# A change to a kernel

A Trainium2 kernel in Tile. Each change is traced through the code before it is run; then its result is given, and at the end why.

## The inputs

From the reference program:

~~~python
D_MODEL = 1024
BATCH = 1
SEQ = 512
DEPTH = 1
HEAD_DIM = 64
ATTN_HEADS = 8
DILATION_GROUPS = ((128, 1), (512, 4), (2048, 16))
N_GROUPS = len(DILATION_GROUPS)
ATTN_WIDTH = ATTN_HEADS * HEAD_DIM
QKV_WIDTH = N_GROUPS * ATTN_WIDTH
BLOCK = 128
ROPE_THETA = 10000.0
NEG_INF = -1e30
SSM_GROUP = 16
SSM_GROUPS = 32
SSM_WIDTH = SSM_GROUP * SSM_GROUPS
SSM_STATE = 64
DT_MIN = 1e-3
DT_MAX = 1e-1
N_BRANCH = 2
IN_WIDTH = 3 * QKV_WIDTH + SSM_WIDTH + N_BRANCH * D_MODEL
D_FF = -(-(8 * D_MODEL) // (3 * 256)) * 256
DN_ALPHA = (2.0 * DEPTH) ** 0.25
DN_BETA = (8.0 * DEPTH) ** -0.25
LN_EPS = 1e-5
kernel_name = "dilated_attn_s5_gated_hybrid_deepnorm"
~~~

The reference program's inputs, by name, type and shape:

~~~text
x: float32 [1, 512, 1024]
w_in: float32 [1, 1024, 7168]
b_gate: float32 [1, 2, 1024]
w_attn_br: float32 [1, 512, 1024]
w_ssm_br: float32 [1, 512, 1024]
w_out: float32 [1, 1024, 1024]
ssm_a_re: float32 [1, 32, 64]
ssm_a_im: float32 [1, 32, 64]
ssm_log_dt: float32 [1, 32]
ssm_b_re: float32 [1, 32, 64, 16]
ssm_b_im: float32 [1, 32, 64, 16]
ssm_c_re: float32 [1, 32, 16, 64]
ssm_c_im: float32 [1, 32, 16, 64]
ssm_d: float32 [1, 512]
w_glu: float32 [1, 512, 1024]
ln1_g: float32 [1, 1024]
ln1_b: float32 [1, 1024]
w_ff_gate: float32 [1, 1024, 2816]
w_ff_up: float32 [1, 1024, 2816]
w_ff_down: float32 [1, 2816, 1024]
ln2_g: float32 [1, 1024]
ln2_b: float32 [1, 1024]
~~~

## The kernel

This version passes the check below. Parts that the changes do not touch are left out, as marked.

~~~python
import math
from collections import deque
from contextlib import ExitStack
import numpy as np
import concourse.bass as bass
import concourse.tile as tile
from concourse import mybir
F32 = mybir.dt.float32
F32R = mybir.dt.float32r
I32 = mybir.dt.int32
AF = mybir.ActivationFunctionType
ALU = mybir.AluOpType
P = 128
S = 512
D = 1024
KT = D // P
NTT = S // P
DFF = 2816
NFF = DFF // P
NH = 8
NPAIR = 4
NG = 32
NGP = 16
ALPHA = 2.0 ** 0.25
EPS = 1e-5
RND = 12582912.0
NEG = -1e30
STEPS = [(which, 0, un, c) for which, uns in (("u", range(2)), ("v", range(2)), ("g", range(6)), ("k", range(2)), ("q", range(2)))
# ... lines 29 to 32 left out
N_GLU = len(STEPS)
N_BR = N_GLU + 4
N_OUT = N_BR + 8
N_FF = N_OUT + 8
NPLAIN = 2
N_DOWN = N_FF + 2 * NPLAIN
NLAST = 4
SCORES = [[30, 33.5, 37, 40, 43.5], [43.5, 48.5, 51.5, 53, 55.5]]
WEIGHTS = [[32, 35.5, 38.5, 42], [45, 50, 52.5, 54]]
TOKENS = np.arange(S).reshape(128, 4).T.reshape(-1)
def by_phase(z):
    return z.rearrange("p (r c) -> p r c", r=4)
def as_phases(z):
    return z.rearrange("p (c r) -> p r c", r=4)
class Later:
    def __init__(self, eng):
        self.eng, self.ops = eng, deque()
    def __getattr__(self, name):
        fn = getattr(self.eng, name)
        return lambda *a, **k: self.ops.append((fn, a, k))
    def take(self, n):
        while n > 0 and self.ops:
            fn, a, k = self.ops.popleft()
            fn(*a, **k)
            n -= 1
    def take_work(self, cols):
        while cols > 0 and self.ops:
            cols -= 100 + math.prod(self.ops[0][1][0].shape[1:])
            self.take(1)
    def take_from(self, other, n):
        for _ in range(n):
            self.ops.append(other.ops.popleft())
    def interleave(self, *others):
        sizes = [len(o.ops) for o in others]
        while any(o.ops for o in others):
            o = max(((len(o.ops) / max(s, 1), -j) for j, (o, s) in enumerate(zip(others, sizes))))
            self.ops.append(others[-o[1]].ops.popleft())
class Weights:
    def __init__(self, nc, pool, split):
        self.nc, self.split_to = nc, split
        self.units, self.raw, self.views = [], {}, {}
        self.free = deque((pool, n) for n in range(3))
        self.held = deque()
        self.pool = pool
        self.n_dma = self.n_split = 0
        self.first_job, self.jobs, self.first_loads, self.after = None, deque(), deque(), None
    def add(self, src, k, slot=None):
        self.units.append((src, k, slot))
    def load(self):
        m = self.n_dma
        if m == len(self.units):
            return
        if self.first_loads and 2 * m == self.first_job:
            self.first_loads.popleft()()
            return
        self.n_dma += 1
        self.raw[m] = self.pool.tile([P, 2048], F32, tag="wraw", name=f"raw{m}", bufs=2)
        self.nc.sync.dma_start(self.raw[m], self.units[m][0])
    def take_slot(self, n):
        pool, j = self.free.popleft()
        self.held.append((pool, j))
        hi = pool.tile([P, 1024], F32R, tag=f"whi{j}", name=f"whi{j}_{n}", bufs=1)
        lo = pool.tile([P, 1024], F32R, tag=f"wlo{j}", name=f"wlo{j}_{n}", bufs=1)
        return hi, lo
    def put(self, n, hi, lo):
        k = self.units[n // 2][1]
        self.views[n] = tuple(z.rearrange("p (k c) -> p k c", k=k) for z in (hi, lo))
    def split(self):
# ... lines 101 to 109 left out
        slot = self.units[m][2]
# ... lines 111 to 117 left out
        if u == 1:
            del self.raw[m]
            self.load()
    def flush(self):
        if self.after:
            self.after()
            self.after = None
    def release(self):
        self.free.append(self.held.popleft())
        self.split()
def emit(ctx, tc, i, out):
    nc = tc.nc
    pe, dve, act, pool, sp = nc.tensor, nc.vector, nc.scalar, nc.gpsimd, nc.sync
    cp = ctx.enter_context(tc.tile_pool(name="cp", bufs=1))
    wp = ctx.enter_context(tc.tile_pool(name="wp", bufs=1))
    ap_ = ctx.enter_context(tc.tile_pool(name="ap_", bufs=4))
    ps = ctx.enter_context(tc.tile_pool(name="ps", bufs=1, space=bass.MemoryType.PSUM))
    dr = ctx.enter_context(tc.tile_pool(name="dr", bufs=1, space=bass.MemoryType.DRAM))
    def bank(n, name):
        return ps.tile([P, 512], F32, tag=f"b{n}", name=name)
    def ring(*ns):
        state = [0]
        def nxt(name):
            state[0] += 1
            return bank(ns[(state[0] - 1) % len(ns)], name)
        return nxt
    dense, scores, turned, outs = ring(0, 1, 2), ring(3, 4), ring(5, 6), ring(7)
    pairs_, heads = ring(6, 7, 4, 5), ring(3, 4, 5, 6)
    def split(hi, lo, src, scale=None):
        if scale is None:
            act.copy(hi, src)
            dve.tensor_tensor(lo, src, hi.bitcast(F32), op=ALU.subtract)
        else:
            act.mul(hi, src, scale)
            dve.scalar_tensor_tensor(lo, src, scale, hi.bitcast(F32), op0=ALU.mult, op1=ALU.subtract)
    def mm3(dst, a, b, first, last):
        pe.matmul(dst, a[0], b[0], start=first, stop=False)
        pe.matmul(dst, a[0], b[1], start=False, stop=False)
        pe.matmul(dst, a[1], b[0], start=False, stop=last)
    def act_pair(name):
        hi = [ap_.tile([P, 4, 512], F32R, tag="act", name=f"{name}_hi{j}") for j in range(2)]
        lo = [ap_.tile([P, 4, 512], F32R, tag="act", name=f"{name}_lo{j}") for j in range(2)]
        return hi, lo
    def kslice(pair, k, cols=slice(None)):
        return pair[0][k // 4][:, k % 4, cols], pair[1][k // 4][:, k % 4, cols]
    pa = ctx.enter_context(tc.tile_pool(name="pa", bufs=1))
    pa_ctx = ExitStack()
    pr = pa_ctx.enter_context(tc.tile_pool(name="pr", bufs=1))
    at = pa_ctx.enter_context(tc.tile_pool(name="at", bufs=2))
    sa = pa_ctx.enter_context(tc.tile_pool(name="sa", bufs=1))
    pw = cp.tile([P, 2, NGP, 5], F32, name="pw")
    a32 = cp.tile([P, 2, NGP, 5], F32, name="a32")
    e1 = cp.tile([P, 2, NGP], F32, name="e1")
    ident = cp.tile([P, P], F32, name="ident")
    def big(n, name, dt=F32):
        return pa.tile([P, 2048], dt, tag=f"big{n}", name=name)
    def gat(n, name, dt=F32):
        return pa.tile([P, 2048], dt, tag=f"gat{n}", name=name)
    def home(n, name, dt=F32):
        return gat(n[1:], name, dt) if isinstance(n, str) else big(n, name, dt)
# ... lines 178 to 201 left out
    warm = at.tile([P, 512], F32, tag="un", name="warm", bufs=4)
    wact = sa.tile([P, 1], F32, name="wact")
# ... lines 204 to 206 left out
    small = sa.tile([P, 3, NGP], F32, name="small")
    def load_xw(queue, k0, k1=None, es=slice(None)):
        ks = slice(k0 % 2, k0 % 2 + (k1 or k0 + 1) - k0)
        queue.dma_start(raws[k0 // 2][:, ks, es], i["xw"].rearrange("p (k e c) -> p k e c", k=KT, e=4)[:, k0 : k1 or k0 + 1, es])
# ... lines 211 to 235 left out
    rope = pr.tile([P, 2, 512], F32, tag="rope", name="rope")
    masks = pr.tile([P, 512], F32, tag="masks", name="masks").rearrange("p (n k) -> p n k", n=2)
    bgate = sa.tile([P, 16], F32, name="bgate")
# ... lines 239 to 241 left out
    dmat = sa.tile([P, 8, 16], F32, name="dmat")
# ... lines 243 to 252 left out
    def t16():
        return t16s[:, next(n16), :]
    def ts(o, a, s1, op0, s2=None, op1=None, eng=dve):
        if s2 is None:
            eng.tensor_scalar(o, a, s1, None, op0=op0)
        else:
            eng.tensor_scalar(o, a, s1, s2, op0=op0, op1=op1)
    def stt(o, a, s1, b, op0, op1, eng=dve):
        eng.scalar_tensor_tensor(o, a, s1, b, op0=op0, op1=op1)
    def tt(o, a, b, op, eng=dve):
        eng.tensor_tensor(o, a, b, op=op)
    def nearest(o, a, scale, eng):
        ts(o, a, scale, ALU.mult, eng=eng)
        ts(o, o, RND, ALU.add, eng=eng)
        ts(o, o, RND, ALU.subtract, eng=eng)
    def exp16(o, a, eng):
# ... lines 269 to 274 left out
        ts(w4, w1, 0.5, ALU.mult, eng=eng)
        stt(w2, w1, 2.12194440e-4, w2, ALU.mult, ALU.add, eng=eng)
        ts(w4, w4, RND, ALU.add, eng=eng)
# ... lines 278 to 280 left out
        tt(w5, w1, w4, ALU.subtract, eng=eng)
        stt(w3, w3, 8.3334519073e-3, w2, ALU.add, ALU.mult, eng=eng)
        ts(wi, w4, 127.0, ALU.add, 8388608.0, ALU.mult, eng=eng)
        stt(w3, w3, 4.1665795894e-2, w2, ALU.add, ALU.mult, eng=eng)
        ts(wj, w5, 127.0, ALU.add, 8388608.0, ALU.mult, eng=eng)
        stt(w3, w3, 1.6666665459e-1, w2, ALU.add, ALU.mult, eng=eng)
        stt(w3, w3, 5.0000001201e-1, w2, ALU.add, ALU.mult, eng=eng)
        tt(w3, w3, w2, ALU.mult, eng=eng)
        stt(w3, w3, 1.0, w2, ALU.add, ALU.add, eng=eng)
        tt(w3, w3, wi.bitcast(F32), ALU.mult, eng=eng)
        tt(o, w3, wj.bitcast(F32), ALU.mult, eng=eng)
    def sincos16(a, parts):
        n, y, y2, s, c, q0, q1, q2, p0, p1 = (t16() for _ in range(10))
        r0, r1 = Later(dve), Later(dve)
# ... lines 295 to 299 left out
        tt(y2, y, y, ALU.mult, eng=r0)
# ... lines 301 to 306 left out
        tt(s, s, y, ALU.mult, eng=r0)
        stt(c, c, -0.5, y2, ALU.add, ALU.mult, eng=r0)
        tt(s, s, y, ALU.add, eng=r0)
        ts(c, c, 1.0, ALU.add, eng=r0)
# ... lines 311 to 323 left out
        tt(so, q0, s, ALU.mult, eng=late)
        tt(co, q0, c, ALU.mult, eng=late)
        tt(p0, q2, c, ALU.mult, eng=late)
        tt(p1, q2, s, ALU.mult, eng=late)
        tt(so, so, p0, ALU.add, eng=late)
        tt(co, co, p1, ALU.subtract, eng=late)
        tt(so, so, q1, ALU.mult, eng=late)
        tt(co, co, q1, ALU.mult, eng=late)
        return so, co
    def cmul(eng, dst_r, dst_i, ar, ai, br, bi, t0, t1):
        eng.tensor_tensor(dst_r, ar, br, op=ALU.mult)
        eng.tensor_tensor(t0, ai, bi, op=ALU.mult)
        eng.tensor_tensor(dst_i, ar, bi, op=ALU.mult)
        eng.tensor_tensor(t1, ai, br, op=ALU.mult)
        eng.tensor_tensor(dst_r, dst_r, t0, op=ALU.subtract)
        eng.tensor_tensor(dst_i, dst_i, t1, op=ALU.add)
    def bc(a, n):
        return a.unsqueeze(2).broadcast_to([P, NGP, n])
    ptmp = sa.tile([P, 2, NGP, 4], F32, name="ptmp")
    def powers(t, eng):
        for n0 in (1, 2, 4):
            lim = min(t.shape[3], 2 * n0 + 1)
            if lim <= n0 + 1:
                break
            s, m = slice(n0 + 1, lim), lim - n0 - 1
            cmul(eng, t[:, 0, :, s], t[:, 1, :, s], t[:, 0, :, 1 : m + 1], t[:, 1, :, 1 : m + 1],
                 bc(t[:, 0, :, n0], m), bc(t[:, 1, :, n0], m), ptmp[:, 0, :, :m], ptmp[:, 1, :, :m])
    are, aim, ldt = (small[:, j, :] for j in range(3))
    dtt, er, cr, ci, den, w0, w1, w2, w3, w4 = (t16() for _ in range(10))
    a4 = sa.tile([P, 2, NGP, 9], F32, name="a4")
    neg = sa.tile([P, 3, NGP], F32, name="neg")
    pwn = sa.tile([P, NGP, 4], F32, name="pwn")
# ... lines 356 to 358 left out
    tt(den, are, are, ALU.mult, eng=lb)
    tt(w0, aim, aim, ALU.mult, eng=lb)
# ... lines 361 to 363 left out
    tt(den, den, w0, ALU.add, eng=lb)
    lb.reciprocal(den, den)
    late.interleave(la, lb)
    tt(er, are, dtt, ALU.mult, eng=late)
    tt(dtt, aim, dtt, ALU.mult, eng=late)
    exp16(er, er, la)
    so, co = sincos16(dtt, [la])
    tt(ar1, er, co, ALU.mult, eng=late)
    tt(ai1, er, so, ALU.mult, eng=late)
    ts(w1, ar1, -1.0, ALU.add, eng=la)
    tt(w2, ai1, aim, ALU.mult, eng=la)
    tt(ci, ai1, are, ALU.mult, eng=la)
    tt(cr, w1, are, ALU.mult, eng=la)
    tt(w3, w1, aim, ALU.mult, eng=la)
    tt(cr, cr, w2, ALU.add, eng=la)
    tt(ci, ci, w3, ALU.subtract, eng=la)
    tt(cr, cr, den, ALU.mult, eng=la)
    tt(ci, ci, den, ALU.mult, eng=la)
    powers(pw, lb)
    bb = pr.tile([P, 512], F32, tag="bb", name="bb").rearrange("p (r g h) -> p r g h", r=2, g=NGP)
# ... lines 384 to 390 left out
    def step_powers(eng):
        ts(bgate, bgate, 0.5, ALU.mult, eng=eng)
        for z, last in ((a4, pw[:, :, :, 4]), (a32, a4[:, :, :, 8])):
            eng.tensor_copy(z[:, :, :, 1], last)
            powers(z, eng)
        for n, z in enumerate((a4[:, 1, :, 1], a32[:, 1, :, 1], a32[:, 1, :, 4])):
            ts(neg[:, n], z, -1.0, ALU.mult, eng=eng)
# ... lines 398 to 407 left out
    def copy_time(j):
        t = big(4 + j, f"xt{j}", F32R).rearrange("p (n k t) -> p n k t", n=2, k=2)
        for n in range(2):
            act.copy(t[:, n].rearrange("p k (c r) -> p k r c", r=4),
                     xp[n][j // 2][:, 2 * (j % 2) : 2 * (j % 2) + 2, :].rearrange("p k (r c) -> p k r c", r=4))
        xt.append((t[:, 0], t[:, 1]))
    zds = [at.tile([P, 512], F32, tag="un", name=f"zd{j}", bufs=4).rearrange("p (i j h) -> p i j h", i=8, j=4) for j in range(2)]
# ... lines 415 to 431 left out
    def by_group(t):
        return t.rearrange("p (i r a j h) -> p i r a j h", i=8, r=2, a=2, j=4)
# ... lines 434 to 436 left out
    ssm = {}
    def make_pm():
        ssm["pm"] = big(0, "pmT").rearrange("p (i r m) -> p i r m", i=8, r=2)
        zf = zs.rearrange("p i r a j h -> p (i r) (a j h)")
        pf = ssm["pm"].rearrange("p i r m -> p (i r m)")
        for q in range(4):
            b = (scores, turned)[q // 2](f"pt{q}")
            for e in range(4):
                pe.transpose(b[:, 128 * e : 128 * e + 128], zf[:, 4 * q + e, :], ident)
            act.copy(pf[:, 512 * q : 512 * (q + 1)], b)
    kdr = dr.tile([NG, 16, 112], F32, name="kdr")
    zer = sa.tile([16, 1, 48], F32, name="zer")
    pool.memset(zer, 0.0)
    act.dma_start(kdr.rearrange("g h e -> h g e")[:, :, 0:48], zer.broadcast_to([16, NG, 48]))
    def make_k():
        late.take(1000)
        ssm["kb"] = b = outs("kb")
        for gq in range(8):
            for r in range(2):
                for q in range(4):
                    half, i_, par = gq // 4, 2 * (gq % 4) + q // 2, 64 * (q % 2)
                    pe.matmul(b[32 * q : 32 * q + 16, 64 * gq : 64 * gq + 64], bb[par : par + 64, r, 2 * i_ + half, :],
                              caf[par : par + 64, i_, r, half, :], start=(r == 0), stop=(r == 1), tile_position=(par, 32 * q))
    def store_k():
        ksb, b = big(1, "ksb")[:, 0:512].rearrange("p (a e) -> p a e", a=8), ssm["kb"]
        for q in range(4):
            rows = slice(32 * q, 32 * q + 16)
            act.copy(ksb[rows], b[rows].rearrange("p (g e) -> p g e", g=8))
            dve.tensor_tensor(ksb[rows, :, 0:16], ksb[rows, :, 0:16], dmat[rows], op=ALU.add)
            sp.dma_start(kdr.rearrange("(a q) h e -> q h a e", q=4)[q][:, :, 48:112], ksb[rows])
        more = big(0, "tm")
        ssm["tm"] = more[:, 0:1024].rearrange("p (g m) -> p g m", g=16)
        ssm["ends"] = more[:, 1024:1536].rearrange("p (r v g u) -> p r v g u", r=2, v=4, g=NGP)
        ssm["carry"] = more[:, 1536:2048].rearrange("p (r g u v) -> p r g u v", r=2, g=NGP, u=4)
    def turn_k(j):
        for half in range(2):
            r0 = 64 * half + 16 * (3 - j)
            sp.dma_start(ssm["tm"][r0 : r0 + 16],
                         kdr.rearrange("g h e -> h g e")[:, 16 * half : 16 * half + 16, 16 * (3 - j) : 16 * (3 - j) + 64])
    def proj_tile(ws, name, mid=None):
        b = dense(name)
        for k in range(KT):
            if k == 4 and mid:
                mid()
            mm3(b, (ws[0][:, k, :], ws[1][:, k, :]), kslice(xp, k), k == 0, k == KT - 1)
        return b
    udr = dr.tile([512, 512], F32, name="udr")
    ydr = dr.tile([512, 512], F32, name="ydr")
    def u_evac(b, n):
        act.copy(ssm["usb"][:, n, :], b)
# ... lines 487 to 489 left out
        def part(k, es, cs):
            xk = kslice(xp, k, cs)
            for a, b in ((0, 0), (0, 1), (1, 0)):
                for e in es:
                    wk = kslice(wup, k, slice(128 * e, 128 * e + 128))
                    pe.matmul(bs[e][:, cs], wk[a], xk[b], start=(k + a + b + cs.start == 0), stop=(k == KT - 1 and a == 1))
# ... lines 496 to 502 left out
    def u_turn():
        act.dma_start(udr.rearrange("(q p) t -> p q t", p=P), ssm["usb"])
        ssm["ut"] = big(2, "ut").rearrange("p (g c) -> p g c", g=16)
        uv = udr.rearrange("(a g h) (j c) -> a j h g c", a=2, h=16, j=4)
        for j in range(4):
            for half in range(2):
                r0 = 64 * half + 16 * (3 - j)
                sp.dma_start(ssm["ut"][r0 : r0 + 16], uv[half][j])
    halves64 = [(e, slice(64 * e, 64 * e + 64)) for e in range(2)]
    def state_inputs(r, m):
        ut, pm = ssm["ut"], ssm["pm"]
        if m == 0:
            ssm["s", r] = home((8, "g2")[r], f"sst{r}").rearrange("p (s g b) -> p s g b", s=8, g=NGP)
        bs = [(scores, turned)[m](f"sb{r}{m}{half}") for half in range(2)]
        for i_ in range(4 * m, 4 * m + 4):
            for half, rows in halves64:
                for par, cols in halves64:
                    c0 = 128 * (i_ % 4)
                    pe.matmul(bs[half][cols, c0 : c0 + 128], pm[rows, i_, r, cols], ut[rows, 2 * i_ + par, :], start=True, stop=True)
        for half, b in enumerate(bs):
            act.copy(ssm["s", r][:, :, 8 * m + half : 8 * m + 8 : 2].rearrange("p s g b -> p g b s"),
                     b.rearrange("p (g b s) -> p g b s", g=4, b=16))
    f1 = sa.tile([P, 2, 4, NGP], F32, name="f1")
    e2 = sa.tile([P, 2, NGP], F32, name="e2")
    def scan():
        s0, s1 = ssm["s", 0], ssm["s", 1]
        ca_, cb_ = (zt[:, 256 * j : 256 * (j + 1)].rearrange("p (g b) -> p g b", g=NGP) for j in range(2))
        mr, mi, mn = (bc(z, 16) for z in (a4[:, 0, :, 1], a4[:, 1, :, 1], neg[:, 0]))
        for s in range(1, 8):
            for cur, x0, m0, x1, m1 in ((s0, s0, mr, s1, mn), (s1, s1, mr, s0, mi)):
                late.tensor_tensor(ca_, x0[:, s - 1], m0, op=ALU.mult)
                late.tensor_tensor(cb_, x1[:, s - 1], m1, op=ALU.mult)
                late.tensor_tensor(cur[:, s], cur[:, s], ca_, op=ALU.add)
                late.tensor_tensor(cur[:, s], cur[:, s], cb_, op=ALU.add)
    def blocks():
# ... lines 538 to 558 left out
        sh = [P, NGP, 4, 4]
        fr, fi = (f1[:, r].rearrange("p u g -> p g u").unsqueeze(3).broadcast_to(sh) for r in range(2))
        pr, pi = (a32[:, r, :, 0:4].unsqueeze(2).broadcast_to(sh) for r in range(2))
        t3, t4 = (zt[:, 512 + 256 * j : 512 + 256 * (j + 1)].rearrange("p (g u v) -> p g u v", g=NGP, u=4) for j in range(2))
        cmul(late, carry[:, 0], carry[:, 1], fr, fi, pr, pi, t3, t4)
        for r in range(2):
            cv = carry[:, r, :, :, 1:4]
# ... lines 566 to 579 left out
    def ssm_out(rnd):
        if rnd == 0:
            late.take(1000)
            ssm["ysb"] = gat(0, "ysb").rearrange("p (a i b c) -> p a i b c", a=2, i=4, b=2)
        ut, h, y = ssm["ut"], ssm["h"], ssm["ysb"]
        tb, cb = ([ring_(f"y{n}{rnd}{e}").rearrange("p (o i c) -> p o i c", o=2, i=2) for e in range(2)]
                  for ring_, n in ((scores, "t"), (turned, "c")))
        for e in range(2):
            for par in range(2):
                for half, rows in halves64:
                    for x, cols in halves64:
                        i_ = 4 * rnd + 2 * e + x
                        pe.matmul(tb[half][cols, par, e], ssm["tm"][rows, 2 * i_ + par, :], ut[rows, 2 * i_ + par, :],
                                  start=True, stop=True)
        for e in range(2):
            for half in range(2):
                for r in range(2):
                    for par, rows in halves64:
                        for x, cols in halves64:
                            i_ = 4 * rnd + 2 * e + x
                            pe.matmul(cb[par][cols, half, e], caf[rows, i_, r, half, :], h[r][rows, 2 * i_ + half, :],
                                      start=(r == 0), stop=(r == 1))
        is_ = slice(2 * rnd, 2 * rnd + 2)
        yf = [y[:, half, is_].rearrange("p i b c -> p (i b c)") for half in range(2)]
        y2 = [at.tile([P, 512], F32, tag="sw", name=f"y2_{rnd}{half}") for half in range(2)]
        for half in range(2):
            for par in range(2):
                act.copy(y[:, half, is_, par], tb[half][:, par])
                tt(y[:, half, is_, par], y[:, half, is_, par], cb[par][:, half], ALU.add)
        for a, b in zip(y2, yf):
            act.square(a, b)
            ts(a, a, 0.044715, ALU.mult, 1.0, ALU.add)
            tt(a, a, b, ALU.mult)
        for a, b in zip(y2, yf):
            act.activation(a, a, AF.Tanh, scale=math.sqrt(2.0 / math.pi))
            stt(b, a, 1.0, b, ALU.add, ALU.mult)
    def turn_y():
        ysb = ssm["ysb"].rearrange("p a i b c -> p (a i) b c")
        yv = ydr.rearrange("(a x b h) (j c) -> x j h a b c", a=8, x=2, b=2, j=4)
        for x in range(2):
            for j in range(4):
                r0 = 64 * x + 16 * j
                for par in range(2):
                    sp.dma_start(yv[x][j][:, :, par], ysb[r0 : r0 + 16, :, par])
        ssm["ych"] = gat(2, "ych")
        sp.dma_start(ssm["ych"].rearrange("p (q t) -> p q t", q=4), ydr.rearrange("(q p) t -> p q t", p=P))
    st = [sa.tile([P, 4, 2, NH], F32, name=f"st{j}") for j in range(2)]
    near_st = sa.tile([P, 4, 2, NH], F32, name="near_st")
    sdr = dr.tile([512, 16], F32, name="sdr")
    oa = [None, None]
    def qk_tile(dv, ws, g, hp, name, mid):
        b = proj_tile(ws, f"p{name}{hp}", mid)
        sw = at.tile([P, 512], F32, tag="sw", name=f"sw{name}{hp}")
        cq = at.tile([P, 512], F32, tag="cq", name=f"cq{name}{hp}")
        dve.stream_shuffle(sw, b, list(range(16, 32)) + list(range(16)))
        tt(cq, b, rope[:, 0, :], ALU.mult)
        tt(sw, sw, rope[:, 1, :], ALU.mult)
        if g == 0:
            tt(as_phases(dv[:, hp, :]), by_phase(cq), by_phase(sw), ALU.add)
        else:
            tt(dv[:, hp, :], cq, sw, ALU.add)
    def v_tiles(dv, ws, j, g, mid):
        if j == 0:
            ssm["vb"] = [bank(7, f"pv{g}{tb}") if tb == 2 else dense(f"pv{g}{tb}") for tb in range(4)]
        for tb, b in enumerate(ssm["vb"]):
            if tb == 2:
                mid()
            for kk in range(2):
                k = 2 * j + kk
                ts_ = slice(128 * tb, 128 * tb + 128)
                mm3(b, kslice(xp, k, ts_) if g else [z[:, kk, ts_] for z in xt[j]], (ws[0][:, kk, :], ws[1][:, kk, :]), k == 0, k == KT - 1)
            if j == 3:
                act.copy(dv[:, tb, :], b)
    units = {}
    def attn_keys(kind, blk):
        if kind == 0:
            return [(qkv[0], kb) for kb in range(max(blk - 1, 0), blk + 1)]
        return [(qkv[1], blk), (qkv[2], blk)]
    def attn_scores(kind, hp):
# ... lines 659 to 675 left out
        for blk in range(NTT):
            ks = attn_keys(kind, blk)
            n = 128 * len(ks)
            un = at.tile([P, 512], F32, tag="un", name=f"un{kind}{hp}{blk}", bufs=4).rearrange("p (h k) -> p h k", h=2)
            for hh in range(2):
# ... lines 681 to 683 left out
                c0 = 256 * (blk % 2)
                dve.tensor_tensor_reduce(pt, banks[blk, hh][:, c0 : c0 + n], masks[:, kind, 256 - n : 256],
                                         -0.125, 3e38, ALU.add, ALU.min, mneg)
                act.activation(pt, pt, AF.Exp, bias=mneg, scale=-1.0, accum_out=zsum)
            units[kind, hp, blk] = ks, un
    def attn_turn(kind, hp):
        for blk in range(NTT):
            ks, un = units[kind, hp, blk]
            tb = heads(f"t{kind}{hp}{blk}").rearrange("p (h k) -> p h k", h=2)
            for hh in range(2):
                for c in range(len(ks)):
                    cs = slice(128 * c, 128 * c + 128)
                    pe.transpose(tb[:, hh, cs], un[:, hh, cs], ident)
            n = 128 * len(ks)
            act.copy(un[:, :, 0:n], tb[:, :, 0:n])
    def attn_values(kind, hp):
# ... lines 700 to 710 left out
        if kind == 0:
            act.copy(by_phase(oa[kind][:, hp, :]), as_phases(ob))
        else:
            act.copy(oa[kind][:, hp, :], ob)
    merged = {}
    def merge_near(n):
        if n == 0:
            merged["wt"] = wt = pr.tile([P, 512], F32R, tag="bb", name="wt").rearrange("p (r e) -> p r e", r=4)
            pool.memset(wt[:, :, 32:P].bitcast(F32), 0.0)
            sp.dma_start(sdr.rearrange("(b p) e -> p b e", p=P), st[0].rearrange("p b e h -> p b (e h)"))
        else:
            sp.dma_start(near_st.rearrange("p r e h -> p (r e h)"), sdr.rearrange("(c r) e -> c (r e)", r=4))
    def merge_sel():
        z = pr.tile([P, 2, 512], F32R, tag="rope", name="selr")
        for kind in range(2):
            hi, lo = (ident[:, c : c + 8].unsqueeze(2).broadcast_to([P, 8, 64]) for c in (8 * kind, 8 * kind + 16))
            tt(z[:, kind].rearrange("p (h m) -> p h m", m=64), hi, lo, ALU.add)
        merged["sel"] = z.rearrange("p k (h m) -> p k h m", h=NPAIR)
    def merge_weights():
        wt = merged["wt"]
        dm = sa.tile([P, 2, 4, NH], F32, name="dm")
        mg, z1 = (sa.tile([P, 4, NH], F32, name=n) for n in ("mg", "z1"))
# ... lines 733 to 739 left out
        tt(mg, mg, z1, ALU.add)
        dve.reciprocal(mg, mg)
        tt(dm, dm, mg.unsqueeze(1).broadcast_to([P, 2, 4, NH]), ALU.mult)
        hi, lo = (wt[:, :, 16 * e : 16 * e + 16].rearrange("p r (k h) -> p k r h", k=2) for e in range(2))
        act.copy(hi, dm)
        tt(lo, dm, hi.bitcast(F32), ALU.subtract)
    def merge_turn():
        b = turned("wt")
        for r in range(4):
            pe.transpose(b[:, 128 * r : 128 * r + 128], merged["wt"][:, r].bitcast(F32), ident)
        merged["w"] = pr.tile([P, 512], F32R, tag="masks", name="whl")
        dve.tensor_copy(merged["w"], b)
    def merge_pair(hp):
        if hp == 0:
            for j, n in (("g1", "h"), (1, "l")):
                merged[n] = home(j, f"at{n}", F32R).rearrange("p (q t) -> p q t", q=4)
        wb = [pairs_(f"wb{hp}{k}") for k in range(2)]
        for kind in range(2):
            pe.matmul(wb[kind], merged["sel"][:, kind, hp, :], merged["w"], start=True, stop=True)
        tt(oa[1][:, hp, :], oa[1][:, hp, :], wb[1], ALU.mult)
        a1 = at.tile([P, 512], F32, tag="cq", name=f"a1{hp}")
        tt(a1, oa[0][:, hp, :], wb[0], ALU.mult)
        tt(a1, a1, oa[1][:, hp, :], ALU.add)
        hi, lo = merged["h"][:, hp, :], merged["l"][:, hp, :]
        act.copy(hi, a1)
        pending.append(lambda: tt(lo, a1, hi.bitcast(F32), ALU.subtract))
    gts = [None] * 4
    def gate_tile(ws, un, c, mid):
        ch = 2 * un + c
        if ch % 4 == 0:
            gts[ch // 4] = big((4, 5, 7, 8)[ch // 4], f"gt{ch // 4}").rearrange("p (q t) -> p q t", q=4)
        b = proj_tile(ws, f"pg{ch}", mid)
        act.activation(gts[ch // 4][:, ch % 4, :], b, AF.Tanh, bias=bgate[:, ch : ch + 1], scale=0.5)
    gluin = {}
    def split_y():
        yh = gat(3, "yh", F32R)
        gluin["y"] = [z.rearrange("p (q t) -> p q t", q=4) for z in (yh, ssm["ych"].bitcast(F32R))]
        src = ssm["ych"].rearrange("p (q t) -> p q t", q=4)
        for q in range(4):
            split(*(z[:, q, :] for z in gluin["y"]), src[:, q, :], 0.5)
    qkv = [None] * 3
    fill = {}
    def at_step(n, fn, *a):
        fill.setdefault(n, []).append((fn, a))
    def run_fill(n):
        for fn, a in fill.pop(n, ()):
            fn(*a)
    def state_products():
        outer(late, zs, bb, pw[:, :, :, 1:5], None)
        outer(la, ca, c_raw, pw[:, :, :, 0:4], pwn)
        step_powers(lb)
        late.interleave(la, lb)
    def drip(first, last, cols):
        for k in range(int(2 * first), int(2 * last)):
            at_step(0.5 * k, late.take_work, cols)
    def drain():
        late.take(1000)
# ... lines 797 to 812 left out
    at_step(13, states)
    for rnd in range(2):
        at_step(28 + rnd, ssm_out, rnd)
    at_step(30, turn_y)
    for kind in range(2):
# ... lines 818 to 825 left out
    def load_norm():
        for j, h in enumerate((0, "g3")):
            xn.append(home(h, f"xn{j}").rearrange("p (t d) -> p t d", t=2))
            sp.dma_start(xn[j], i["x"].rearrange("(t p) d -> p t d", p=P)[:, 2 * j : 2 * j + 2, :])
        xn.append(home("g2", "lnb").rearrange("p (e d) -> p e d", e=2))
        sp.dma_start(xn[2], i["ln1"].unsqueeze(0).broadcast_to([P, 2, D]))
    def flush():
        while pending:
            pending.pop(0)()
# ... lines 835 to 841 left out
    for hp in range(NPAIR):
# ... lines 843 to 854 left out
    for n in range(4, N_GLU):
        kind, g, un, c = STEPS[n]
        def mid(n=n):
            run_fill(n)
        if kind == "g":
            gate_tile(w.views[n], un, c, mid)
        else:
            if un == 0 and c == 0:
                dv = home({"k": (1, "g3", "g0"), "q": (8, 2, 1), "v": (3, "g1", 0)}[kind][g], f"{kind}{g}")
                if qkv[g] is None:
                    qkv[g] = [None] * 3
                qkv[g]["qkv".index(kind)] = dv.rearrange("p (b c) -> p b c", b=4)
            dv = qkv[g]["qkv".index(kind)]
            if kind == "v":
                v_tiles(dv, w.views[n], 2 * un + c, g, mid)
            else:
                qk_tile(dv, w.views[n], g, 2 * un + c, f"{kind}{g}", mid)
        w.release()
        run_fill(n + 0.5)
    gh_, gl_ = (home(j, f"g{n}", F32R).rearrange("p (q t) -> p q t", q=4) for j, n in (("g0", "h"), (2, "l")))
    glu = ring(0, 1, 2, 3)
    for n in range(4):
        ws = w.views[N_GLU + n]
        bs = []
        for e in range(2):
            b = glu(f"gl{n}{e}")
            co = slice(128 * e, 128 * e + 128)
            for k in range(4):
                mm3(b, (ws[0][:, k, co], ws[1][:, k, co]), (gluin["y"][0][:, k, :], gluin["y"][1][:, k, :]), k == 0, k == 3)
            bs.append(b)
        th = at.tile([P, 512], F32, tag="sw", name=f"th{n}")
        act.activation(th, bs[1], AF.Tanh, scale=0.5)
        stt(th, th, 1.0, bs[0], ALU.add, ALU.mult)
        flush()
        split(gh_[:, n, :], gl_[:, n, :], th, 0.5)
        w.release()
        run_fill(N_GLU + n)
        run_fill(N_GLU + n + 0.5)
    mx = act_pair("mix")
    for n in range(8):
        ws = w.views[N_BR + n]
        src = (gh_, gl_) if n < 4 else (merged["h"], merged["l"])
        bs = [glu(f"b{n}{c}") for c in range(2)]
        def part(c, ks):
            co = slice(128 * c, 128 * c + 128)
            for k in ks:
                mm3(bs[c], (ws[0][:, k, co], ws[1][:, k, co]), (src[0][:, k, :], src[1][:, k, :]), k == 0, k == 3)
# ... lines 902 to 907 left out
        for c, (ch, t0, t1) in enumerate(ts_):
            if n < 4:
                stt(t1, t1, 1.0, bs[c], ALU.add, ALU.mult)
            else:
                stt(t0, t0, 1.0, bs[c], ALU.add, ALU.mult)
                tt(t0, t0, t1, ALU.add)
                act.mul(kslice(mx, ch)[0], t0, 0.5)
        flush()
        if n >= 4:
            for ch, t0, _ in ts_:
# ... lines 918 to 922 left out
    pb = ctx.enter_context(tc.tile_pool(name="pb", bufs=1))
    bt = ctx.enter_context(tc.tile_pool(name="bt", bufs=2))
# ... lines 925 to 928 left out
    epsb = bt.tile([P, 1], F32, name="epsb", bufs=1)
    pool.memset(epsb, -0.5)
    def rstd(mv):
        ts(mv[:, 2:3], mv[:, 1:2], EPS, ALU.add)
        pool.tensor_tensor(mv[:, 3:4], mv[:, 2:3], epsb, op=ALU.pow)
    def norm_first(z, mv, ln, cs):
        stt(z[:, cs], z[:, cs], mv[:, 0:1], ln[:, 0, cs], ALU.subtract, ALU.mult)
    def norm_second(z, mv, ln, cs):
        stt(z[:, cs], z[:, cs], mv[:, 3:4], ln[:, 1, cs], ALU.mult, ALU.add)
    halves = [slice(512 * e, 512 * e + 512) for e in range(2)]
    def normalize(z, mv, ln):
        for cs in halves:
            norm_first(z, mv, ln, cs)
        for cs in halves:
            norm_second(z, mv, ln, cs)
    def normalize_shared(z, mv, ln, between=None):
        nm = bt.tile([P, 1], F32, tag="nm", name="nm")
        lo, hi = halves
        norm_first(z, mv, ln, lo)
        if between:
            between()
        stt(nm, mv[:, 0:1], -1.0, mv[:, 3:4], ALU.mult, ALU.mult)
        norm_second(z, mv, ln, lo)
        act.activation(z[:, hi], z[:, hi], AF.Identity, bias=nm, scale=mv[:, 3:4])
        pool.tensor_tensor(z[:, hi], z[:, hi], ln[:, 0, hi], op=ALU.mult)
        pool.tensor_tensor(z[:, hi], z[:, hi], ln[:, 1, hi], op=ALU.add)
    bst1 = [bt.tile([P, 2, 6], F32, name=f"bsta{t}", bufs=1) for t in range(NTT)]
    hp_ = tuple([home(h, f"h{n}{j}", F32R).rearrange("p (k t) -> p k t", k=4) for j, h in enumerate(hs)] for n, hs in (("h", (7, 8)), ("l", ("g1", 1))))
    ht = []
    NPR = NFF // 2
    ra, rb = {}, {}
    def load_a(j):
        if j < NPR:
            ra[j] = wp.tile([P, 2048], F32, tag="wraw", name=f"ra{j}", bufs=2)
            sp.dma_start(ra[j], i["w_gu"][2 * j])
        else:
            w.load()
    def load_b(j):
        if j < NPR:
            rb[j] = home(("g0", 2)[j % 2], f"rb{j}")
            sp.dma_start(rb[j], i["w_gu"][2 * j + 1])
    w.first_loads.extend((lambda j=j: load_a(j)) for j in (1, 2))
    def wo_mm(d, n, t):
        ws = w.views[N_OUT + n]
        for k in range(2):
            kk = 2 * (n % 4) + k
            mm3(d, kslice(mx, kk, slice(128 * t, 128 * t + 128)), (ws[0][:, k, :], ws[1][:, k, :]), kk == 0, kk == KT - 1)
    def wo_out(d, t, e):
        cs = slice(512 * e, 512 * e + 512)
        stt(hn[t][:, cs], xn[t // 2][:, t % 2, cs], ALPHA, d, ALU.mult, ALU.add)
        dve.bn_stats(bst1[t][:, e, :], hn[t][:, cs])
    hturn = ring(4, 5, 6, 7)
    def turn_h(t):
        z = hn[t]
        tsl = slice(128 * t, 128 * t + 128)
        if t % 2 == 0:
            ht.append(home((0, "g3")[t // 2], f"ht{t // 2}").rearrange("p (k t) -> p k t", k=KT))
        for j in range(2):
            b = hturn(f"hb{t}{j}")
# ... lines 988 to 1007 left out
    mvs = [bt.tile([P, 4], F32, name=f"mva{t}", bufs=1) for t in range(NTT)]
    for t in range(NTT):
# ... lines 1010 to 1015 left out
        wo_out(od[t], t, 1)
        dve.bn_aggr(mvs[t][:, 0:2], bst1[t])
        rstd(mvs[t])
        if t < 2:
# ... lines 1020 to 1024 left out
    hdr = dr.tile([P, NTT, D], F32, name="hdr")
    FF_HOMES = ("act", "g2", 0, "g3", 4, 5)
    ffs = {}
    def ff_at(f, n):
        if f // 4 not in ffs:
            h = FF_HOMES[f // 4]
            z = ap_.tile([P, 2048], F32, tag="act", name=f"ff{f // 4}") if h == "act" else home(h, f"ff{f // 4}")
            ffs[f // 4] = z.rearrange("p (f t) -> p f t", f=4)
        return ffs[f // 4][:, f % 4 : f % 4 + n, :]
    def ff_mm(f, e, cs):
        if (f, e) not in fb:
            fb[f, e] = bank((2 * f + e) % 8, f"fg{f}{e}")
        ws = w.views[N_FF + 2 * f + e]
        for k in range(KT):
            mm3(fb[f, e][:, cs], (ws[0][:, k, :], ws[1][:, k, :]), kslice(hp_, k, cs), k == 0, k == KT - 1)
    def ff_gate(f):
        th = bt.tile([P, 1024], F32, tag="fth", name=f"fth{f}", bufs=1)[:, 0:512]
        act.activation(th, fb[f, 0], AF.Tanh, scale=0.5)
        stt(th, th, 1.0, fb[f, 0], ALU.add, ALU.mult)
        tt(ff_at(f, 1)[:, 0, :], th, fb[f, 1], ALU.mult)
# ... lines 1045 to 1066 left out
        def rest():
            tt(lo, src, hi.bitcast(F32), ALU.subtract)
            if n == 7:
                load_a(j + 2)
            elif n == 4:
                load_b(j + 2)
        w.after = rest
# ... lines 1074 to 1094 left out
    def taken(name, j):
        snap[name] = bt.tile([P, 512], F32, tag=f"snap{name}", name=f"snap{name}{j}", bufs=1)
        return snap[name]
    def quarter(c):
        return quad[:, c].rearrange("p e t -> p (e t)")
    def finish_pair(j):
        th, gate, up = snap["th"], quad[:, :, 0, :], quad[:, :, 1, :]
        stt(th, th, 1.0, gate, ALU.add, ALU.mult)
        tt(ff_at(2 * j, 2).rearrange("p f (h t) -> p (f h) t", h=2), th, up, ALU.mult)
    def evict(j, n):
        if n == 1:
# ... lines 1106 to 1118 left out
        else:
            act.copy(quarter(2), psb[j, "x"])
            snap["th"] = bt.tile([P, 1024], F32, tag="fth", name=f"fth{j}s", bufs=1).rearrange("p (c t) -> p c t", c=4)
            act.activation(snap["th"], quad[:, :, 0, :], AF.Tanh, scale=0.5)
    for n in range(3):
        ff_mm(n // 2, n % 2, slice(0, 256))
# ... lines 1125 to 1134 left out
    t23 = [ap_.tile([P, KT, 256], F32R, tag="act", name=f"t23{n}") for n in "hl"]
    t4 = ap_.tile([P, 2, 4, 256], F32R, tag="act", name="t4")
# ... lines 1137 to 1151 left out
    SPLIT_HOMES = ((7, "g1"), (8, 1), ("act", "act"), ("act", 6), ("act", "g2"), (0, "g3"))
    def ff_split(jj):
        s_ = jj // 2
        if s_ not in ffhl:
            ffhl[s_] = [(ap_.tile([P, 2048], F32R, tag="act", name=f"ff{n}{s_}") if h == "act" else home(h, f"ff{n}{s_}", F32R))
                        .rearrange("p (f t) -> p f t", f=4) for n, h in zip("hl", SPLIT_HOMES[s_])]
        fs = slice(2 * (jj % 2), 2 * (jj % 2) + 2)
        split(ffhl[s_][0][:, fs, :], ffhl[s_][1][:, fs, :], ffs[s_][:, fs, :], 0.5)
# ... lines 1160 to 1167 left out
    for j, h in enumerate(("g0", 2)):
        hns.append(home(h, f"hr{j}").rearrange("p (t d) -> p t d", t=2))
        sp.dma_start(hns[j], hdr[:, 2 * j : 2 * j + 2, :])
    hn = [hns[t // 2][:, t % 2, :] for t in range(NTT)]
# ... lines 1172 to 1174 left out
    def store(queues, t, z, cs):
        for h, q in enumerate(queues):
            q.dma_start(out_rows[t, 64 * h : 64 * h + 64, cs], z[64 * h : 64 * h + 64, cs])
    acc = [[bank((4 + 2 * t + e) % 8, f"dn{t}{e}") for e in range(2)] for t in range(NTT)]
    def down(dst, k, t, cs, first, last):
        ws = w.views[N_DOWN + k]
        tsl = slice(128 * t, 128 * t + 128)
        mm3(dst, [z[:, k % 4, tsl] for z in ffhl[k // 4]],
            (ws[0][:, 0, cs], ws[1][:, 0, cs]), first, last)
# ... lines 1184 to 1193 left out
    bsts = [bt.tile([P, 4, 6], F32, name=f"bstb{t}", bufs=1) for t in range(NTT)]
    mvs = [bt.tile([P, 4], F32, name=f"mvb{t}", bufs=1) for t in range(NTT)]
    quarters = [slice(a, b) for a, b in ((0, 256), (256, 512), (512, 832), (832, 1024))]
    def last_quarter(q):
        b = bank(4 + q, f"dq{q}")[:, 0 : quarters[q].stop - quarters[q].start]
        for k in range(NFF - NLAST, NFF):
            down(b, k, NTT - 1, quarters[q], k == NFF - NLAST, k == NFF - 1)
        tt(end[:, quarters[q]], end[:, quarters[q]], b, ALU.add)
        dve.bn_stats(bsts[NTT - 1][:, q, :], end[:, quarters[q]])
    for t in range(NTT - 1):
        z, bst, mv = hn[t], bsts[t], mvs[t]
        for e, cs in enumerate(halves):
            for k in range(NFF - NLAST, NFF):
                down(acc[t][e], k, t, cs, False, k == NFF - 1)
            stt(z[:, cs], z[:, cs], ALPHA, acc[t][e], ALU.mult, ALU.add)
            dve.bn_stats(bst[:, e, :], z[:, cs])
        dve.bn_aggr(mv[:, 0:2], bst[:, 0:2])
        rstd(mv)
        normalize_shared(z, mv, lnb2, (lambda: last_quarter(0)) if t == NTT - 2 else None)
# ... lines 1213 to 1215 left out
        last_quarter(q)
    mv = mvs[NTT - 1]
    dve.bn_aggr(mv[:, 0:2], bsts[NTT - 1])
    rstd(mv)
    for cs in halves:
        norm_first(end, mv, lnb2, cs)
    for q, cs in zip((act, sp), halves):
        norm_second(end, mv, lnb2, cs)
        q.dma_start(out_rows[NTT - 1, :, cs], end[:, cs])
def constants():
    f32 = np.float32
    half = 32
    inv = (f32(10000.0) ** (-np.arange(half, dtype=f32) / f32(half))).astype(f32)
    ang = (TOKENS.astype(f32)[:, None] * inv[None, :]).astype(f32).astype(np.float64)
    p = np.arange(P)
    fr = ((p % 64) // 32) * 16 + p % 16
    sgn = np.where((p % 32) >= 16, 1.0, -1.0)
    cos = np.cos(ang).astype(f32).T[fr]
    sin = (np.sin(ang).astype(f32).T[fr] * sgn[:, None]).astype(f32)
    rope = np.stack([cos, sin], 1)
    order = np.arange(P)
    q, j = order[:, None], order[None, :]
    near = np.concatenate([j >= q, j <= q], 1)
    order = TOKENS[:P] // 4
    q, j = order[:, None], order[None, :]
    far = np.concatenate([j <= q, (j <= q) & ((q - j) % 4 == 0)], 1)
    masks = np.stack([near, far], 1)
    masks = np.where(masks, f32(0.0), f32(NEG)).astype(f32)
    return {"rope": rope, "masks": masks, "ident": np.eye(P, dtype=f32)}
def layout(a):
    x = a["x"][0][TOKENS]
    w = a["w_in"][0]
    hd = np.concatenate([np.arange(0, 16), np.arange(32, 48), np.arange(16, 32), np.arange(48, 64)])
    perm = (np.arange(NH)[:, None] * 64 + hd[None, :]).reshape(-1)
    parts = [w[:, 4608:5120]]
    for g in range(3):
        parts.append(w[:, 1536 + 512 * g : 1536 + 512 * g + 512][:, perm])
        parts.append(w[:, 512 * g : 512 * g + 512][:, perm])
        parts.append(w[:, 3072 + 512 * g : 3072 + 512 * g + 512])
    parts.append(w[:, 5120:])
    def units(m, nk, cols):
        k, c = m.shape
        t = m.reshape(k // (nk * P), nk, P, c // cols, cols).transpose(0, 3, 2, 1, 4)
        return np.ascontiguousarray(t.reshape(-1, P, nk * cols))
    def pairs(m, nk, cols):
        k, c = m.shape
        t = m.reshape(nk, P, c // (2 * cols), 2, cols).transpose(2, 1, 3, 0, 4)
        return t.reshape(-1, P, 2 * nk * cols)
    glu = np.stack([a["w_glu"][0][:, :512].reshape(512, 4, P), a["w_glu"][0][:, 512:].reshape(512, 4, P)], 2)
    gu = np.stack([a["w_ff_gate"][0].reshape(D, NFF, P), a["w_ff_up"][0].reshape(D, NFF, P)], 2).reshape(D, 2 * DFF)
    gu = pairs(gu, 8, P).reshape(NFF, P, 2, 2, 512)
    gu = np.concatenate([gu[:NPLAIN], gu[NPLAIN:].transpose(0, 1, 3, 2, 4)]).reshape(NFF, P, 2048)
    parts = [units(p, 4, 512) if j in (0, 3, 6, 9) else pairs(p, 8, P) for j, p in enumerate(parts)]
    def state(m):
        return m.reshape(2, 8, 2, 64, *m.shape[2:]).transpose(2, 3, 1, 0, *range(4, m.ndim + 2)).reshape(P, NGP, *m.shape[2:])
    are, aim = state(a["ssm_a_re"][0]), state(a["ssm_a_im"][0])
    ldt = state(np.broadcast_to(a["ssm_log_dt"][0][:, None], (NG, 64)))
    br, bi = (state(a[n][0]).reshape(P, 256) for n in ("ssm_b_re", "ssm_b_im"))
    cr, ci = (state(a[n][0].transpose(0, 2, 1)).reshape(P, 256) for n in ("ssm_c_re", "ssm_c_im"))
    dm = np.zeros((4, 32, 8, 16), np.float32)
    d = a["ssm_d"][0].reshape(8, 4, 16)
    for h in range(16):
        dm[:, h, :, h] = d[:, :, h].T
    xw = np.stack([x.T.reshape(KT, P, 2, 256), parts[0].reshape(2, P, 4, 512).transpose(0, 2, 1, 3).reshape(KT, P, 2, 256)], 2)
    xw[0] = xw[0].transpose(0, 2, 1, 3)
    xw = xw.transpose(1, 0, 2, 3, 4).reshape(P, KT * 1024)
    return {
        "x": x, "xw": xw, "w_in": np.concatenate(parts), "w_br": np.concatenate([units(a[n][0], 4, 256).reshape(2, 2, P, 1024).transpose(0, 2, 1, 3).reshape(2, P, 2048)
                                for n in ("w_ssm_br", "w_attn_br")]),
        "w_glu": pairs(glu.reshape(512, 1024), 4, 256), "w_out": units(a["w_out"][0], 4, 512)[[0, 2, 1, 3]],
        "w_gu": gu, "w_dn": units(a["w_ff_down"][0], 2, 1024),
        "bgate": a["b_gate"][0].reshape(16, P).T, "ssm_small": np.stack([are, aim, ldt], 1),
        "ssm_bc": np.stack([np.stack([br, bi], 1), np.stack([cr, ci], 1)], 1),
        "dmat": dm.reshape(P, 8, 16), "ln1": np.stack([a["ln1_g"][0], a["ln1_b"][0]]),
        "ln2": np.stack([a["ln2_g"][0], a["ln2_b"][0]]),
    }
def build(inputs):
    import concourse.bacc as bacc
    a = {k: np.asarray(v) for k, v in inputs.items()}
    arrays = {f"in_{k}": np.ascontiguousarray(v) for k, v in {**layout(a), **constants()}.items()}
    nc = bacc.Bacc("TRN2", target_bir_lowering=False, num_devices=1)
    aps = {k[3:]: nc.dram_tensor(k, v.shape, mybir.dt.from_np(v.dtype), kind="ExternalInput").ap()
           for k, v in arrays.items()}
    out = nc.dram_tensor("out_dram", (S, D), F32, kind="ExternalOutput").ap()
    with tile.TileContext(nc) as tc:
        with ExitStack() as ctx:
            with tc.manual_schedule():
                emit(ctx, tc, aps, out)
    return nc, arrays
def kernel(**inputs):
    from concourse.bass_utils import run_bass_kernel_spmd
    nc, arrays = build(inputs)
    r = run_bass_kernel_spmd(nc, [arrays], core_ids=[0])
    return np.asarray(r.results[0]["out_dram"]).reshape(1, S, D)
~~~

## The check

Each version is built for the chip and then run in the instruction-level simulator with its race detector on. The run must end, and the outputs must be finite and agree with the reference within bounds. A version can fail by a data race, a semaphore race, a deadlock, NaN or inf, wrong values, a read of memory that it has not written, or a refusal by the build. The simulator fills memory that was never written with NaN and refuses most reads of bytes that still belong to an earlier tile. Tile gives a tile its slot at its first write; tiles of one tag take their slots in the order in which the code first writes them, while other ready work may be reordered; a deadlock over slots is found when the kernel is built.

## Change 1, to the kernel above

~~~diff
--- before.py
+++ after.py
@@ -601,7 +601,8 @@
                                       start=(r == 0), stop=(r == 1))
         is_ = slice(2 * rnd, 2 * rnd + 2)
         yf = [y[:, half, is_].rearrange("p i b c -> p (i b c)") for half in range(2)]
-        y2 = [at.tile([P, 512], F32, tag="sw", name=f"y2_{rnd}{half}") for half in range(2)]
+        y2 = at.tile([P, 2, 512], F32, tag=("sw", "cq")[rnd], name=f"y2_{rnd}", bufs=1)
+        y2 = [y2[:, half] for half in range(2)]
         for half in range(2):
             for par in range(2):
                 act.copy(y[:, half, is_, par], tb[half][:, par])
@@ -629,15 +630,18 @@
     oa = [None, None]
     def qk_tile(dv, ws, g, hp, name, mid):
         b = proj_tile(ws, f"p{name}{hp}", mid)
-        sw = at.tile([P, 512], F32, tag="sw", name=f"sw{name}{hp}")
-        cq = at.tile([P, 512], F32, tag="cq", name=f"cq{name}{hp}")
-        dve.stream_shuffle(sw, b, list(range(16, 32)) + list(range(16)))
-        tt(cq, b, rope[:, 0, :], ALU.mult)
-        tt(sw, sw, rope[:, 1, :], ALU.mult)
+        if hp % 2 == 0:
+            ssm["z"] = at.tile([P, 2, 512], F32, tag=("sw", "cq")[hp // 2], name=f"z{name}{hp}", bufs=1)
+        z = ssm["z"]
         if g == 0:
-            tt(as_phases(dv[:, hp, :]), by_phase(cq), by_phase(sw), ALU.add)
+            out, rot, args = as_phases(dv[:, hp, :]), as_phases(z[:, hp % 2, :]), [by_phase(v) for v in (b, rope[:, 0, :], rope[:, 1, :])]
         else:
-            tt(dv[:, hp, :], cq, sw, ALU.add)
+            out, rot, args = dv[:, hp, :], z[:, hp % 2, :], (b, rope[:, 0, :], rope[:, 1, :])
+        tt(out, args[0], args[1], ALU.mult)
+        tt(rot, args[0], args[2], ALU.mult)
+        if hp % 2 == 1:
+            for q in range(4):
+                pool.dma_start(dv[32 * q : 32 * q + 32, hp - 1 : hp + 1, :], z[32 * (q ^ 1) : 32 * (q ^ 1) + 32], accum_op=ALU.add)
     def v_tiles(dv, ws, j, g, mid):
         if j == 0:
             ssm["vb"] = [bank(7, f"pv{g}{tb}") if tb == 2 else dense(f"pv{g}{tb}") for tb in range(4)]
@@ -757,7 +761,10 @@
         for kind in range(2):
             pe.matmul(wb[kind], merged["sel"][:, kind, hp, :], merged["w"], start=True, stop=True)
         tt(oa[1][:, hp, :], oa[1][:, hp, :], wb[1], ALU.mult)
-        a1 = at.tile([P, 512], F32, tag="cq", name=f"a1{hp}")
+        if hp % 2 == 0:
+            flush()
+            merged["a"] = at.tile([P, 2, 512], F32, tag="cq", name=f"a1{hp}", bufs=1)
+        a1 = merged["a"][:, hp % 2]
         tt(a1, oa[0][:, hp, :], wb[0], ALU.mult)
         tt(a1, a1, oa[1][:, hp, :], ALU.add)
         hi, lo = merged["h"][:, hp, :], merged["l"][:, hp, :]
@@ -882,7 +889,7 @@
             for k in range(4):
                 mm3(b, (ws[0][:, k, co], ws[1][:, k, co]), (gluin["y"][0][:, k, :], gluin["y"][1][:, k, :]), k == 0, k == 3)
             bs.append(b)
-        th = at.tile([P, 512], F32, tag="sw", name=f"th{n}")
+        th = at.tile([P, 2, 512], F32, tag="sw", name=f"th{n}", bufs=1)[:, 0]
         act.activation(th, bs[1], AF.Tanh, scale=0.5)
         stt(th, th, 1.0, bs[0], ALU.add, ALU.mult)
         flush()
@@ -1228,8 +1235,8 @@
     inv = (f32(10000.0) ** (-np.arange(half, dtype=f32) / f32(half))).astype(f32)
     ang = (TOKENS.astype(f32)[:, None] * inv[None, :]).astype(f32).astype(np.float64)
     p = np.arange(P)
-    fr = ((p % 64) // 32) * 16 + p % 16
-    sgn = np.where((p % 32) >= 16, 1.0, -1.0)
+    fr = p % 32
+    sgn = np.where((p % 64) >= 32, -1.0, 1.0)
     cos = np.cos(ang).astype(f32).T[fr]
     sin = (np.sin(ang).astype(f32).T[fr] * sgn[:, None]).astype(f32)
     rope = np.stack([cos, sin], 1)
@@ -1245,12 +1252,10 @@
 def layout(a):
     x = a["x"][0][TOKENS]
     w = a["w_in"][0]
-    hd = np.concatenate([np.arange(0, 16), np.arange(32, 48), np.arange(16, 32), np.arange(48, 64)])
-    perm = (np.arange(NH)[:, None] * 64 + hd[None, :]).reshape(-1)
     parts = [w[:, 4608:5120]]
     for g in range(3):
-        parts.append(w[:, 1536 + 512 * g : 1536 + 512 * g + 512][:, perm])
-        parts.append(w[:, 512 * g : 512 * g + 512][:, perm])
+        parts.append(w[:, 1536 + 512 * g : 1536 + 512 * g + 512])
+        parts.append(w[:, 512 * g : 512 * g + 512])
         parts.append(w[:, 3072 + 512 * g : 3072 + 512 * g + 512])
     parts.append(w[:, 5120:])
     def units(m, nk, cols):
~~~

### Trace

1. The hunks in diff order.
- `ssm_out`: `y2` becomes one [P,2,512] tile per round, tag "sw" for round 0 and "cq" for round 1, bufs=1, viewed as two halves.
- `qk_tile`: shuffle, `sw` and `cq` go. `ssm["z"]` [P,2,512] holds two hp rotation products, tag "sw" for hp 0/1 and "cq" for hp 2/3. Four accumulating DMAs on `pool` per pair add it into `dv`.
- `merge_pair`: `a1` is half of a shared "cq" tile, with `flush()` before each new one.
- GLU loop: `th` is half 0 of a [P,2,512] "sw" tile, bufs=1.
- `constants`: `fr` and `sgn` change.
- `layout`: `hd`/`perm` go; q and k columns keep natural order.

2. Space. Each tag had 2 slots of 2048 B per partition, 4096 B. Each now has 1 slot of 2*512*4 = 4096 B. Every printed user of "sw" and "cq" carries the new shape and bufs=1. No growth.

3. Is the rotation arithmetic right? Partition p of a pair tile is dimension d = p%64 of one of two heads. The frequency is d%32 = p%32, which is `fr`. The product is z[p] = b[p]·sin·sgn[p], with sgn -1 for d≥32 and +1 for d<32. The DMA adds `z[32*(q^1)...]` to quadrant q: 0 takes 1, 1 takes 0, 2 takes 3, 3 takes 2. For d<32 the result is x[d]cos − x[d+32]sin; for d≥32 it is x[d]cos + x[d−32]sin. In the old code the sign was applied at the destination after the shuffle: −1 for the first 16 partitions of each 32, + for the others. Same function, with the sign moved to the source side. Both members of a pair share the frequency, so applying sin before the move is harmless. Correct.

4. Is the natural column order consistent? Both k and q lose `perm`, so the dot product over a head is unchanged; v never had it. Heads still occupy 64 columns each. `parts` keeps its order and `j in (0, 3, 6, 9)` still selects u and the three v's.

5. Group 0's phases. Old: `as_phases(dv) = by_phase(cq) + by_phase(sw)`. New: `out` is `as_phases(dv[:, hp, :])`, `rot` is `as_phases(z[:, hp % 2, :])`, and the inputs are `by_phase` of b and both rope rows, all [P,4,128]. So z has dv's final token order and the flat DMA matches element to element. For g>0 everything is flat. The local name `out` shadows the outer one only inside `qk_tile`.

6. Operand legality. The two multiplies read `b` in PSUM and rope in SBUF: one PSUM input each, fp32 outputs in SBUF. The DMA is SBUF to SBUF, fp32 both sides, shape [32,2,512] on each. The Trainium skill, in its DMA page, ties accumulation to DMAs issued from GpSimd, and `pool` issues these. Partition appears only in dim 0. Each destination element is named once.

7. Can an accumulate lose data? The DMA page warns that an accumulate reads its destination and writes it later, with nothing held in between. The four DMAs of a pair have disjoint destination partitions. The earlier writer of those bytes is `tt(out, ...)` on VectorE; the Tile layer sees the overlap in `dv` and makes the DMA wait. The writes for hp 2,3 lie in other columns. PE readers of `dv` wait on DMA completion because the DMA writes the tile. All 1024 elements per partition of z are written by the two calls before the DMA reads them. No race found.

8. Can a score read a tile before the pair's DMA is traced? hp 0 is final only after hp 1's call. The visible steps: u 0–3, v0 4–7, then `g` 8–19 if c takes two values, k0 20–23, q0 24–27. `SCORES[0]` starts at 30, after all of q0. For kind 1 the first is 43.5, after step 43. All visible blocks have even lengths, so an odd step ends a pair: the pair at 42,43 is complete at 43.5. The remaining rows of `STEPS` are left out, so the exact hp is not printed; the parity favours the change.

9. Can a bufs=1 tile deadlock? `proj_tile(ws, ..., mid)` runs `mid` before the new z is taken, but on odd hp the previous z is still open: its second half and its DMA come later. A fill in that `mid` taking the same tag would wait for a later instruction. `ssm_out` is the case: `at_step(28 + rnd, ssm_out, rnd)`. Step 28 starts a block (28 steps before it). If it is hp 0, no z is open, and y2_0 takes "sw" after q0's hp 0/1 DMAs. After the projection z takes "sw", waiting for y2_0's last `stt`, already traced. At step 29, hp 1, z is open in "sw" and y2_1 takes "cq", last held by q0's hp 2/3 z, whose DMAs are issued. No cycle. If 28 and 29 are v or gate steps, nothing is open.

10. Within y2: `for a, b in zip(y2, yf)` takes two [P,512] views; both halves are written by `act.square` before they are read. The tile is released after the last `stt` of the round.

11. `merge_pair`. hp 0 takes "cq", hp 1 uses half 1. The deferred `tt(lo, a1, ...)` reads the old tile. At hp 2, would the new tile wait for deferred reads not yet traced? `flush()` runs first and pops them, so the old tile's readers all precede. Each lambda keeps its own `a1`. At hp 0 the flush clears anything pending. `flush` is defined before the main loops that run the fills. The call times of `merge_pair` are left out, but its inputs need kind 1's last attention (`WEIGHTS[1]` ends at 54, `SCORES[1]` at 55.5), after the last `qk_tile`, so no open z holds "cq".

12. GLU `th`: n=1's `act.activation` waits for n=0's `split(..., th, 0.5)`, traced in that iteration. Half 1 is never written and never read. `merge_pair` uses the other tag, so there is no nested hold.

13. Neighbours on the queues. The pool DMAs wait on DVE products traced earlier; pool work, such as the `wt` memset, follows in order. Removing the shuffle leaves `b` with two DVE readers; its bank is freed after the second.

14. Rope reuse: `merge_sel` takes tag "rope" and must wait for the last `rope[:, 1, :]` read, a VectorE product traced before. "masks" and "bb" are not affected.

15. Weighing. No fault follows from printed lines. The riskiest new access is an open z over `mid` at step 29, if that step is hp 1 of a pair, closed by `tag=("sw", "cq")[rnd]`; next is the accumulate into `dv`, closed by tracked dependencies and disjoint quadrants. The residual risk is in the unseen `STEPS` rows and unseen fills. The forecast is a pass.

Verdict before the run: it passes the check (chance of passing: 78 in 100).

### Result

The version passed the check.

## Why change 1 passed

A near version deadlocked:

~~~text
DeadlockException: Deadlock detected!
Tile raw33_3560 (needed by I-3561, InstDMACopy from kernel.py::90) is waiting for a slot of tag 'wraw' of pool 'wp' (bufs=2); all of that tag's slots are held by raw31_3383, raw32_3455.
Tile a12_3545 (needed by I-3546, InstTensorTensor from kernel.py::263) is waiting for a slot of tag 'cq' of pool 'at' (bufs=1); all of that tag's slots are held by a11_3509.
Tile b20_3610 (needed by I-3612, InstMatmult from kernel.py::154) is waiting for a slot of tag 'b0' of pool 'ps' (bufs=1); all of that tag's slots are held by b00_3517.
If the tiles on a line above must be live at the same time, raise bufs= for their tag or give some of them another tag.
[cut]
~~~

From that version to this one:

~~~diff
--- before.py
+++ after.py
@@ -762,5 +762,8 @@
             pe.matmul(wb[kind], merged["sel"][:, kind, hp, :], merged["w"], start=True, stop=True)
         tt(oa[1][:, hp, :], oa[1][:, hp, :], wb[1], ALU.mult)
-        a1 = at.tile([P, 2, 512], F32, tag="cq", name=f"a1{hp}", bufs=1)[:, 0]
+        if hp % 2 == 0:
+            flush()
+            merged["a"] = at.tile([P, 2, 512], F32, tag="cq", name=f"a1{hp}", bufs=1)
+        a1 = merged["a"][:, hp % 2]
         tt(a1, oa[0][:, hp, :], wb[0], ALU.mult)
         tt(a1, a1, oa[1][:, hp, :], ALU.add)
~~~

The easiest place to break was `merge_pair`. Its last use of `a1` is deferred: `pending.append(lambda: tt(lo, a1, hi.bitcast(F32), ALU.subtract))` is emitted only when `flush()` runs. With one "cq" slot, a new tile first written before that call waits for a reader that comes later in the code.

The near version took a fresh tile for every hp with `bufs=1` and no flush. Its message says `a12_3545`, needed by I-3546, waits for the "cq" slot held by `a11_3509`. That is the hp 2 tile against the hp 1 tile, whose deferred subtract was still pending. The lines on `raw33_3560` and `b20_3610` are likely consequences: the stalled work stands in front of what would free them.

Here hp 0 and 1 write the two halves of one tile, so hp 1 needs no new slot. At hp 2, `if hp % 2 == 0:` runs `flush()` before `merged["a"] = at.tile(...)`, so both earlier subtracts precede the first write of the new tile. hp 3 uses its second half. The original kernel was protected by two "cq" slots.

The rule comes from the message and from Tile's slot behaviour: all readers of a slot's holder must be emittable before the next tile's first write. The deadlock was found while building, so nothing reached a chip.

The trace in hindsight. The forecast was right. Step 11 decided it: it asked whether the hp 2 tile would wait for reads not yet traced, and closed that with `flush()` coming first. The near version's message names exactly that pair of tiles. Step 15 ranked a possible open z at step 29 as riskiest; the demonstrated risk was the one in step 11.

Step 8 rested on left-out rows of `STEPS`, step 9 on the same rows and unseen fills, and step 11 partly on the unseen call times of `merge_pair`. The pass settles, for the simulator, the doubts on pair completeness, slot order and rotation values. It settles nothing about the accumulating DMAs on a chip.

To carry over. When a change cuts a tag to one slot, list every reader that is deferred through a queue such as `pending`, and check that it is emitted before the next tile of that tag is first written.
